# A change to a kernel

A Trainium2 kernel in Tile. Each change is traced through the code before it is run; then its result is given, and at the end why.

## The inputs

From the reference program:

~~~python
D_MODEL = 1024
BATCH = 1
SEQ = 1024
DEPTH = 2
A_HEADS = 4
A_DK = 128
A_DV = 128
A_KD = A_HEADS * A_DK
A_WIDTH = A_HEADS * A_DV
A_CHUNK = 64
B_Q_HEADS = 8
B_KV_HEADS = 2
B_HEAD_DIM = 64
B_WIDTH = B_Q_HEADS * B_HEAD_DIM
B_KV_WIDTH = B_KV_HEADS * B_HEAD_DIM
WINDOW = 128
ROPE_DIM = B_HEAD_DIM // 4
ROPE_THETA = 500000.0
AB_IN_WIDTH = 2 * A_KD + 2 * A_WIDTH + B_WIDTH + 2 * B_KV_WIDTH
AB_OUT_WIDTH = A_WIDTH + B_WIDTH
POOL_WINDOWS = (2, 4, 8, 16)
POOL_GROUPS = 4
POOL_GROUP = D_MODEL // POOL_GROUPS
D_FF = 2816
CONV_WIDTH = 3
N_EVEN = (DEPTH + 1) // 2
N_ODD = DEPTH // 2
ALPHA = (2.0 * DEPTH) ** 0.25
BETA = (8.0 * DEPTH) ** -0.25
LN_EPS = 1e-5
RMS_EPS = 1e-6
kernel_name = "hybrid_hgrn2_swa_pool_convffn_deepnorm"
F32 = jnp.float32
_drawn_inputs = setup_inputs
def setup_inputs(seed: int = 0) -> dict:
    key = jax.random.key(seed)
    ks = jax.random.split(key, 20)
    n = jax.random.normal
    D = D_MODEL
    x = n(ks[0], (BATCH, SEQ, D), F32)
    c = n(ks[1], (BATCH, D), F32)
    offs = jax.random.randint(ks[2], (BATCH, 1), 0, 4096, dtype=jnp.int32)
    positions = offs + jnp.arange(SEQ, dtype=jnp.int32)[None, :]
    ada_w = n(ks[3], (DEPTH, D, 6 * D), F32) * D ** -0.5
    ada_b = 0.02 * n(ks[4], (DEPTH, 6 * D), F32)
    ln_g = 1.0 + 0.02 * n(ks[5], (DEPTH, 2, D), F32)
    ln_b = 0.02 * n(ks[6], (DEPTH, 2, D), F32)
    ab_w_in = n(ks[7], (N_EVEN, D, AB_IN_WIDTH), F32) * D ** -0.5
    ab_w_out = n(ks[8], (N_EVEN, AB_OUT_WIDTH, D), F32) * (AB_OUT_WIDTH ** -0.5 * BETA)
    hgrn_lb_raw = 0.5 * n(ks[9], (N_EVEN, A_KD), F32)
    hgrn_norm_g = 1.0 + 0.02 * n(ks[10], (N_EVEN, A_DV), F32)
    attn_sinks = 0.5 * n(ks[11], (N_EVEN, B_Q_HEADS), F32)
    pool_w = n(ks[12], (N_ODD, POOL_GROUPS, POOL_GROUP, POOL_GROUP), F32) * (POOL_GROUP ** -0.5 * BETA)
    pool_scale = 1.0 + 0.02 * n(ks[13], (N_ODD, D), F32)
    ffn_w_up = n(ks[14], (DEPTH, D, 2 * D_FF), F32) * D ** -0.5
    ffn_conv_w = n(ks[15], (DEPTH, CONV_WIDTH, D_FF), F32) * CONV_WIDTH ** -0.5
    ffn_conv_b = 0.02 * n(ks[16], (DEPTH, D_FF), F32)
    ffn_w_down = n(ks[17], (DEPTH, D_FF, D), F32) * (D_FF ** -0.5 * BETA)
    return {"x": x, "c": c, "positions": positions, "ada_w": ada_w, "ada_b": ada_b,
            "ln_g": ln_g, "ln_b": ln_b, "ab_w_in": ab_w_in, "ab_w_out": ab_w_out,
            "hgrn_lb_raw": hgrn_lb_raw, "hgrn_norm_g": hgrn_norm_g, "attn_sinks": attn_sinks,
            "pool_w": pool_w, "pool_scale": pool_scale, "ffn_w_up": ffn_w_up,
            "ffn_conv_w": ffn_conv_w, "ffn_conv_b": ffn_conv_b, "ffn_w_down": ffn_w_down}
def setup_inputs(seed=0):
    import zlib
    import numpy as np
    out = dict(_drawn_inputs(seed))
    spreads = {}
    factors = {'ada_b': 2.831,
     'hgrn_norm_g': 25.859,
     'attn_sinks': 34.689,
     'pool_scale': 23.691,
     'ffn_conv_b': 8.0}
    for name, (base, spread) in spreads.items():
        noise = np.random.default_rng([zlib.crc32(name.encode()), seed]).standard_normal(out[name].shape)
        drawn = base * np.exp(spread * noise) if base else spread * noise
        out[name] = __import__('jax').numpy.asarray(drawn.astype(out[name].dtype))
    for name, factor in factors.items():
        out[name] = (out[name] * factor).astype(out[name].dtype)
    return out
~~~

## The kernel

This version passes the check below. Parts that the changes do not touch are left out, as marked.

~~~python
from contextlib import ExitStack
import numpy as np
import concourse.bass as bass
import concourse.tile as tile
from concourse import mybir
from concourse._compat import with_exitstack
F32 = mybir.dt.float32
F32R = mybir.dt.float32r
I32 = mybir.dt.int32
U8 = mybir.dt.uint8
AF = mybir.ActivationFunctionType
ALU = mybir.AluOpType
PSUM = bass.MemoryType.PSUM
P = 128
D = 1024
T = 1024
NH = 2
HT = T // NH
NT = HT // P
KT = D // P
FF = 2816
FT = FF // P
CHUNKS = ((0, 8), (8, 8), (16, 6))
HK = KT // 2
FP = FT // 2
DEPTH = 2
ALPHA = (2.0 * DEPTH) ** 0.25
LN_EPS = 1e-5
RMS_EPS = 1e-6
LEVELS = (1, 2, 4, 8, 16, 32, 64)
NEG = -1.0e30
TWO_PI = 2.0 * np.pi
INV_2PI = float(np.float32(1.0 / TWO_PI))
MAGIC = 12582912.0
C1 = 6.28125
C2 = float(np.float32(np.float16(TWO_PI - C1)))
C3 = float(np.float32(TWO_PI - C1 - C2))
PI_F = 3.1415925
T2_BUFS = 25
B4_BUFS = 10
A4_BUFS = 16
R_SWA = 1
R_HEAD = 0.9
R_NP = 3
WS_BUFS = 4
WH_BUFS = 4
AHEAD = 2
KEEP = 5
PIN = 1
EARLY = (16, 22)
EARLY_CONV = (0, 12)
FILL = 0.65
HEADS_Q = (0, 4, 1, 5, 2, 6, 3, 7)
@with_exitstack
def trunk(ctx: ExitStack, tc: tile.TileContext, a: dict, out: bass.AP):
    nc = tc.nc
    V, S, PE = nc.vector, nc.scalar, nc.tensor
    cp = ctx.enter_context(tc.tile_pool(name="cp", bufs=1))
    wp = ctx.enter_context(tc.tile_pool(name="wp", bufs=1))
    hp = ctx.enter_context(tc.tile_pool(name="hp", bufs=A4_BUFS))
    dp = ctx.enter_context(tc.tile_pool(name="dp", bufs=1, space=bass.MemoryType.DRAM))
    tp = ctx.enter_context(tc.tile_pool(name="tp", bufs=1))
    sp = ctx.enter_context(tc.tile_pool(name="sp", bufs=1))
    pm = ctx.enter_context(tc.tile_pool(name="pm", bufs=4, space=PSUM))
    pa = ctx.enter_context(tc.tile_pool(name="pa", bufs=4, space=PSUM))
    def t2(name, w=HT):
        return tp.tile([P, HT + 16], F32, tag="t2", name=name, bufs=T2_BUFS)[:, :w]
    def b4(name):
        return tp.tile([P, 1024], F32, tag="b4", name=name, bufs=B4_BUFS)
    def sm(shape, name, bufs=4, dt=F32):
        return sp.tile(shape, dt, tag=name, name=name, bufs=bufs)
    def mm(name):
        return pm.tile([P, 512], F32, tag="mm", name=name)
    def ax(name):
        return pa.tile([P, 512], F32, tag="ax", name=name)
    def col(t, i):
        return t[:, i : i + 1]
    active = []
    def start(gen, rate):
        active.append([gen, rate, 0])
        return gen
    def tick():
        for item in list(active):
            item[2] += item[1]
            while item[2] >= 1:
                item[2] -= 1
                with ExitStack() as order:
                    for i in behind:
                        order.enter_context(tc.issue_after(i.ins))
                    over = next(item[0], active) is active
                if over:
                    active.remove(item)
                    break
    def finish(gen=None, keep=0):
        if gen is not None:
            for _ in gen:
                pass
            active[:] = [x for x in active if x[0] is not gen]
        else:
            while len(active) > keep:
                for _ in active.pop(0)[0]:
                    pass
    def load(name, shape, dt=F32, src=None):
        t = cp.tile(shape, dt, tag=name, name=name)
        nc.sync.dma_start(t, a[name] if src is None else src)
        return t
    cb = load("c", [P, D], src=a["c"].broadcast_to([P, D]))
    S.activation(cb, cb, AF.Silu)
    adab = load("ada_bT", [P, 96])
    mean_f = t2("mean_f", P)
    V.memset(mean_f, 1.0 / D)
    mean_w = cp.tile([P, P], F32R, tag="mean_w", name="mean_w")
    S.copy(mean_w, mean_f)
    mean_c = mean_w[:, 0:1].bitcast(F32)
    mods = {
        (l, ch): cp.tile([P, KT], F32, tag=f"mod{l}{ch}", name=f"mod{l}{ch}")
        for l in range(DEPTH)
        for ch in range(6)
    }
    done = set()
    def ada_tile(l, ch, k):
        w = wp.tile([P, 1024], F32, tag="ws", name="adast", bufs=WS_BUFS)
        nc.sync.dma_start(w, a["ada_wT"][l, ch * KT + k])
        V.tensor_tensor_reduce(
            out=w, in0=w, in1=cb, scale=1.0, scalar=0.0, op0=ALU.mult, op1=ALU.add,
            accum_out=col(mods[l, ch], k),
        )
    def ada_bias(l, ch, k0=0, k1=KT):
        m = mods[l, ch][:, k0:k1]
        c0 = l * 48 + ch * KT
        V.tensor_tensor(m, m, adab[:, c0 + k0 : c0 + k1], ALU.add)
    def ada_iter():
        for l, ch in ((0, 2), (0, 4), (0, 3), (0, 5), (1, 1), (1, 0), (1, 2), (1, 4), (1, 3), (1, 5)):
            for k in range(KT):
                ada_tile(l, ch, k)
                if k == KT - 1:
                    ada_bias(l, ch)
                    done.add((l, ch))
                yield
    filler = ada_iter()
    pace = [FILL, 0]
    def fill():
        pace[1] += pace[0]
        while pace[1] >= 1:
            pace[1] -= 1
            next(filler, None)
    def need(*keys):
        while not all(k in done for k in keys):
            next(filler)
    def wgran(src, n=1024, hl=None):
        st = wp.tile([P, 1024], F32, tag="ws", name="wst", bufs=WS_BUFS)
        nc.sync.dma_start(st[:, :n], src)
        return parts(st, n, hl)
    def again(src, key, n, hl):
        if hl is None:
            t = wp.tile([P, 2, 1024], F32R, tag="wh", name="whl", bufs=WH_BUFS)
            hl = (t[:, 0, :], t[:, 1, :])
        nc.sync.dma_start(hl[1][:, :n].bitcast(F32), wlo[key])
        st = wp.tile([P, 1024], F32, tag="ws", name="wst", bufs=WS_BUFS)
        nc.sync.dma_start(st[:, :n], src)
        S.copy(hl[0][:, :n], st[:, :n])
        return hl
    wlo = {}
    def parts(st, n=1024, hl=None):
        if hl is None:
            t = wp.tile([P, 2, 1024], F32R, tag="wh", name="whl", bufs=WH_BUFS)
            hl = (t[:, 0, :], t[:, 1, :])
        made[:] = split(hl[0][:, :n], hl[1][:, :n], st[:, :n])
        return hl
    made = []
    behind = []
    worder = []
    for hf in range(NH):
        if hf:
            worder += [("w_tok", g, i) for i in range(2) for g in range(3)]
        for hd in range(4):
            if hf or hd:
                worder += [("w_feat", 2 * hd), ("w_feat", 2 * hd + 1)]
            worder += [("w_tok", 3 + hd, 0), ("w_tok", 3 + hd, 1)]
    for hf in range(NH):
        worder += [("w_out", j) for j in range(KT)]
    for l in range(DEPTH):
        worder += [("w_up", l, i) for i in range(EARLY[l])]
        worder += [("late", l, i) for i in range(EARLY[l])]
        worder += [("pair", l, i) for i in range(EARLY[l], FT)]
        for hf in range(NH):
            final = (l, hf) == (DEPTH - 1, NH - 1)
            for g in range(KT // 2):
                for c0, n in CHUNKS[:2] if final else CHUNKS:
                    worder += [("w_dn", l, hf, j, c0, n) for j in (2 * g, 2 * g + 1)]
            if final:
                worder += [("w_dn", l, hf, j, *CHUNKS[2]) for j in range(KT)]
    fetched = []
    splits = {}
    def stage(src):
        st = wp.tile([P, 1024], F32, tag="ws", name="wst", bufs=WS_BUFS)
        nc.sync.dma_start(st, src)
        return st
    def pair_weights(l, i, whole):
        wa, wb = stage(a["w_up"][l, i]), stage(a["w_up"][l, FT + i])
        a11, a12, a21, a22 = wa[:, :512], wa[:, 512:], wb[:, :512], wb[:, 512:]
        ga = parts(wa) if whole else None
        f = wp.tile([P, 1024], F32, tag="ws", name="wsum", bufs=WS_BUFS)
        V.tensor_tensor(f[:, :512], a21, a22, ALU.add)
        V.tensor_tensor(f[:, 512:], f[:, :512], a11, ALU.subtract)
        s4 = t2("s4")
        V.tensor_tensor(s4, a12, f[:, 512:], ALU.subtract)
        V.tensor_tensor(a21, a11, a21, ALU.subtract)
        gf = parts(f)
# ... lines 210 to 212 left out
        half = lambda g, i: tuple(x[:, i * 512 : (i + 1) * 512] for x in g)
        g = {"s1": half(gf, 0), "s2": half(gf, 1), "s3": half(gb, 0), "a22": half(gb, 1), "s4": gs}
        if whole:
            g |= {"a11": half(ga, 0), "a12": half(ga, 1)}
# ... lines 217 to 239 left out
    def weight(*key, ahead=AHEAD):
        while len(fetched) < ahead + 1 and worder:
            fetch()
        k, w = fetched.pop(0)
        assert k == key, (k, key)
        return w
    def split(hi, lo, src):
        return S.copy(hi, src), V.tensor_tensor(lo, src, hi.bitcast(F32), ALU.subtract)
    PASSES = ((0, 0), (0, 1), (1, 0))
    def gemm(ps, w, act, nk):
        n = nk * len(PASSES)
        i = 0
        for k in range(nk):
            for wi, hi in PASSES:
                PE.matmul(ps, w[wi][:, k * P : (k + 1) * P], act(k, hi), start=i == 0, stop=i == n - 1)
                i += 1
            if k == (nk + 2) // 3 - 1 or k == (2 * nk + 2) // 3 - 1:
                tick()
        fill()
    def rsqrt(v, n, name):
        y = sm([P, NT], name + "y")[:, :n]
        t = sm([P, NT], name + "t")[:, :n]
        V.tensor_scalar(y.bitcast(I32), v.bitcast(I32), 1, None, ALU.logical_shift_right)
        V.tensor_scalar(y.bitcast(I32), y.bitcast(I32), -1.0, float(0x5F3759DF), ALU.mult, ALU.add)
        for _ in range(3):
            V.scalar_tensor_tensor(t, y, -0.5, y, ALU.mult, ALU.mult)
            V.tensor_tensor(t, t, v, ALU.mult)
            V.scalar_tensor_tensor(y, t, 1.5, y, ALU.add, ALU.mult)
        return y
    def layer_norm(r, w=HT, s=None):
        if s is None:
            s = t2("lns")[:, :w]
            V.tensor_tensor(s, r[0], r[1], ALU.add)
# ... lines 273 to 276 left out
        mu = ax("mu")[:, :w]
        if w < HT:
            PE.matmul(mu, mean_w.bitcast(F32), s, start=True, stop=True)
        else:
# ... lines 281 to 313 left out
    def ln_vecs(i, l, sc, sh):
        g, b = lng[:, i * KT : (i + 1) * KT], lnb[:, i * KT : (i + 1) * KT]
        q = [cp.tile([P, KT], F32, tag=f"v{i}{z}", name=f"v{i}{z}") for z in range(4)]
        o = cp.tile([P, KT], F32, tag=f"v{i}o", name=f"v{i}o")
        V.tensor_scalar(o, mods[l, sc], 1.0, None, ALU.add)
        V.tensor_tensor(q[0], g, o, ALU.mult)
        V.tensor_tensor(q[1], b, o, ALU.mult)
        V.tensor_tensor(q[1], q[1], mods[l, sh], ALU.add)
        V.tensor_scalar(q[2], g, ALPHA, None, ALU.mult)
        V.tensor_scalar(q[3], b, ALPHA, None, ALU.mult)
        return q
    def modulate(n, j, sv, tv, hl, act=False, keep=None):
        hf = t2("hf")
        S.activation(hl[j][:, 0, :], n, AF.Identity, bias=col(tv, j), scale=col(sv, j))
        if act:
            S.activation(hf, n, AF.Identity, bias=col(tv, j), scale=col(sv, j))
        else:
            V.tensor_scalar(hf, n, col(sv, j), col(tv, j), ALU.mult, ALU.add)
        V.tensor_tensor(hl[j][:, 1, :], hf, hl[j][:, 0, :].bitcast(F32), ALU.subtract)
        if keep is not None:
            (nc.scalar if act else nc.sync).dma_start(keep, hf)
    def a4(name):
        return hp.tile([P, 1024], F32R, tag="a4", name=name)
    def two(t):
        return t.rearrange("p (two t) -> p two t", two=2)
    def hl8(name):
        return [two(a4(f"{name}_{j}")) for j in range(KT)]
    s0 = cp.tile([P, KT], F32, tag="s0", name="s0")
    t0 = mods[0, 0]
    h0 = [hl8("h0_0"), None]
    def load_h0(hf):
        for k in range(KT):
            x = t2("x0")
            nc.sync.dma_start(x, a["xT"][hf, k])
            modulate(x, k, s0, t0, h0[hf])
            yield
    def first_h0():
        for k in range(KT):
            for ch in (1, 0):
                ada_tile(0, ch, k)
                ada_bias(0, ch, k, k + 1)
            V.tensor_scalar(col(s0, k), col(mods[0, 1], k), 1.0, None, ALU.add)
            x = t2("x0")
            nc.sync.dma_start(x, a["xT"][0, k])
            modulate(x, k, s0, t0, h0[0], act=k > 0)
            yield
    def tok_products(ps, w, h, k, t, first, last):
        for pi, (wi, hi) in enumerate(PASSES):
            PE.matmul(
                ps[t // 2][:, (t % 2) * 256 : (t % 2 + 1) * 256],
                h[k][:, hi, t * P : (t + 1) * P],
                w[wi][:, (k % 4) * 256 : (k % 4 + 1) * 256],
                start=first and pi == 0 and t % 2 == 0,
                stop=last and pi == 2 and t % 2 == 1,
            )
    def swa_tiles(hf):
        z = [b4(f"z{g}_{hf}").rearrange("p (t c) -> p t c", t=NT) for g in range(3)]
        ps = [[mm("zt"), mm("zt")], [mm("zt"), ax("zt")], [ax("zt"), ax("zt")]]
        return z, ps
    def swa_copy(z, ps):
        for g in (0, 2, 1):
            for t in range(0, NT, 2):
                put = V.tensor_copy if t else S.copy
                put(z[g][:, t : t + 2, :], ps[g][t // 2].rearrange("p (t c) -> p t c", t=2))
# ... lines 378 to 392 left out
    def first_in():
        h = h0[0]
        z, ps = swa_tiles(0)
        pf = [mm("af"), ax("aq")]
        more = [(a4("w0"), a4("w0")) for i in range(4)]
        feed = first_h0()
# ... lines 399 to 426 left out
    def head_in(hd, hf, pf=None):
        h = h0[hf]
        act = lambda k, hi: h[k][:, hi, :]
        if pf is None:
            ps = mm("af")
            gemm(ps, weight("w_feat", 2 * hd), act, KT)
        else:
# ... lines 434 to 439 left out
        tick()
        if pf is None:
            ps = mm("aq")
            gemm(ps, weight("w_feat", 2 * hd + 1), act, KT)
        else:
# ... lines 445 to 451 left out
        for t in range(0, NT, 2):
            ps = mm("zt")
            for u in range(2):
                i = 0
# ... lines 456 to 478 left out
    icnt = cp.tile([P, 4, 16], F32, tag="icnt", name="icnt")
    nc.sync.dma_start(icnt, a["icnt"].broadcast_to([P, 4, 16]))
    lmask = cp.tile([P, 7 * 256], U8, tag="lmask", name="lmask")
    for i in range(2):
        st = wp.tile([P, 1024], F32, tag="ws", name="lmst", bufs=WS_BUFS)
# ... lines 484 to 488 left out
    nsink = cp.tile([P, 8], F32, tag="nsink", name="nsink")
    V.tensor_scalar(nsink, sink, -1.0, None, ALU.mult)
    raw = load("lb_raw", [P, 4])
    lb = cp.tile([P, 4], F32, tag="lb", name="lb")
    omlb = cp.tile([P, 4], F32, tag="omlb", name="omlb")
    lbr = cp.tile([P, 4], F32, tag="lbr", name="lbr")
# ... lines 495 to 501 left out
    posf = cp.tile([P, 8], F32, tag="posf", name="posf")
    V.tensor_copy(posf, posi)
    freq = load("freq", [P, 8], src=a["freq"].broadcast_to([P, 8]))
    ang = cp.tile([P, 8, 8], F32, tag="ang", name="ang")
    kk = cp.tile([P, 8, 8], F32, tag="kk", name="kk")
    sin = cp.tile([P, 8, 8], F32, tag="sin", name="sin")
    cos = cp.tile([P, 8, 8], F32, tag="cos", name="cos")
# ... lines 509 to 525 left out
    ob = {}
    og = {}
    kTs = {}
    zkv = {}
# ... lines 530 to 543 left out
    def mixer_swa(z, hf):
# ... lines 545 to 561 left out
        def queries(t):
            qp = ax("qp")
            for j in range(4):
                PE.transpose(qp[:, j * P : (j + 1) * P], z[j // 2][:, t, (j % 2) * P : (j % 2 + 1) * P], ident)
            qT = t2("qT")
            S.copy(qT, qp)
            return qT
        def scores(t, qT):
# ... lines 570 to 572 left out
            elif t == 0:
                srcs = [(0, 1, kTs[hf - 1][:, HT - P : HT]), (1, 1, kT[:, 0:P])]
            else:
                srcs = [(0, 2, kT[:, (t - 1) * P : (t + 1) * P])]
# ... lines 577 to 614 left out
            V.tensor_tensor(es, es, rs, ALU.add)
            V.reciprocal(es, es)
            for kv in range(2):
                for j in range(4):
                    V.tensor_scalar(
                        p[kv][:, j, lo:256], p[kv][:, j, lo:256], col(es, kv * 4 + j), None, ALU.mult
                    )
            return p
        def turn(t, kv, p):
            r = []
            for kb in (1,) if hf * NT + t == 0 else (0, 1):
                tpz = ax("tpz")
                for j in range(4):
                    PE.transpose(tpz[:, j * P : (j + 1) * P], p[:, j, kb * P : (kb + 1) * P], ident)
                pT = t2("pT")
                if kb:
                    V.tensor_copy(pT, tpz)
                else:
                    S.copy(pT, tpz)
                r.append((kv, kb, pT))
            return r
        def values(t, parts):
            op = ax("op")
            for kb in (0, 1):
                for kv, kb_, pT in parts:
                    if kb_ != kb:
                        continue
                    half, blk = (hf, t) if kb else (hf, t - 1) if t else (hf - 1, NT - 1)
                    vv = zkv[half][:, blk, kv * 64 : kv * 64 + 64]
                    PE.matmul(
                        op[kv * 64 : kv * 64 + 64, :], vv, pT, start=kb == 0 or len(parts) == 2, stop=kb == 1
                    )
            opv = op.rearrange("p (g q) -> p g q", g=4)
            for i in range(2):
                S.copy(o[i][:, :, t * P : (t + 1) * P], opv[:, 2 * i : 2 * i + 2, :])
        prev = None
        qT = queries(0)
        yield
        for t in range(NT):
            cur = yield from scores(t, qT)
            yield
            if prev is not None:
                parts = turn(t - 1, 0, prev[0])
                yield
                parts += turn(t - 1, 1, prev[1])
                yield
            if t < NT - 1:
                qT = queries(t + 1)
                yield
            if prev is not None:
                values(t - 1, parts)
                yield
            prev = cur
        parts = turn(NT - 1, 0, prev[0])
        yield
        parts += turn(NT - 1, 1, prev[1])
        yield
        yield
        values(NT - 1, parts)
        yield
    def mixer_head(st, hd, hf):
        f, K, q, Q, z = st
        tot = t2("tot")
        att = t2("att")
        def level(lhs, rhs):
            ps = ax("att")
            for c in range(NT):
                s = slice(c * P, (c + 1) * P)
                PE.matmul(ps[:, s], lhs[:, s], rhs[:, s], start=True, stop=True)
            return ps
        ps = level(K, q)
        V.tensor_tensor(
            att.rearrange("p (c t) -> p c t", c=NT),
            ps.rearrange("p (c t) -> p c t", c=NT),
            ident.unsqueeze(1).broadcast_to([P, NT, P]),
            ALU.mult,
        )
        yield
        cur, off = f, 0
        for li, m in enumerate(LEVELS):
            nb = HT // (2 * m)
            ps = level(K, Q)
            view = lambda t, i: t.rearrange("p (b two m) -> p b two m", two=2, m=m)[:, :, i, :]
            pr = cur.rearrange("p (b two) -> p b two", two=2)
            t_first, t_second = pr[:, :, 0:1], pr[:, :, 1:2]
            V.tensor_tensor(view(Q, 1), view(Q, 1), t_first.broadcast_to([P, nb, m]), ALU.mult)
            V.tensor_tensor(view(K, 0), view(K, 0), t_second.broadcast_to([P, nb, m]), ALU.mult)
            nxt = tot[:, off : off + nb]
            off += nb
            V.tensor_tensor(nxt.unsqueeze(2), t_first, t_second, ALU.mult)
            cur = nxt
            V.copy_predicated(
                view(att, 1),
                lmask[:, li * 256 : (li + 1) * 256].rearrange("p (b m) -> p b m", m=m),
                view(ps, 1),
            )
            yield
        kp = ax("ktp")
        for c in range(NT):
            PE.transpose(kp[:, c * P : (c + 1) * P], K[:, c * P : (c + 1) * P], ident)
        kt = q
        S.copy(kt, kp)
        yield
        yield
        up = ax("up")
        for c in range(NT):
            if hf == NH - 1 and c == NT - 1:
                continue
            PE.matmul(up[:, c * P : (c + 1) * P], kt[:, c * P : (c + 1) * P], z[:, c, 0:P], start=True, stop=True)
        st_in = [states.get(hd)]
        for c in range(NT):
            if hf == NH - 1 and c == NT - 1:
                continue
            new = cp.tile([P, P], F32, tag="st", name="st", bufs=10)
            if st_in[c] is None:
                V.tensor_copy(new, up[:, 0:P])
            else:
                V.scalar_tensor_tensor(new, st_in[c], col(cur, c), up[:, c * P : (c + 1) * P], ALU.mult, ALU.add)
            st_in.append(new)
        states[hd] = st_in[-1]
        yield
        op = ax("ho")
        for c in range(NT):
            s = slice(c * P, (c + 1) * P)
            PE.matmul(op[:, s], att[:, s], z[:, c, 0:P], start=True, stop=st_in[c] is None)
            if st_in[c] is not None:
                PE.matmul(op[:, s], Q[:, s], st_in[c], start=False, stop=True)
            if c == 1:
                yield
        ssq = sm([P, NT], "ssq", 2)
        junk = sm([P, P], "junk", 1)
        for c in range(NT):
            S.activation(junk, op[:, c * P : (c + 1) * P], AF.Square, accum_out=col(ssq, c))
        V.tensor_scalar(ssq, ssq, 1.0 / P, RMS_EPS, ALU.mult, ALU.add)
        y = rsqrt(ssq, NT, "rms")
        sg = f
        sgv = sg.rearrange("p (c t) -> p c t", c=NT)
        S.activation(sgv, z[:, :, P:256], AF.Sigmoid)
        V.tensor_tensor(sgv, sgv, z[:, :, P:256], ALU.mult)
        V.tensor_tensor(sgv, sgv, normg.unsqueeze(1).broadcast_to([P, NT, P]), ALU.mult)
        yield
        o = t2("og")
        og[hf, hd] = o
        for c in range(NT):
            s = slice(c * P, (c + 1) * P)
            V.scalar_tensor_tensor(o[:, s], op[:, s], col(y, c), sg[:, s], ALU.mult, ALU.mult)
        yield
    def join_head(hf, hd):
        o = o_hl[hf]
        ps = ax("ogT")
        for c in range(NT):
            s = slice(c * P, (c + 1) * P)
            PE.transpose(ps[:, s], og[hf, hd][:, s], ident)
        split(o[hd][:, 0, :], o[hd][:, 1, :], ps)
    def join_swa(hf):
        o = o_hl[hf]
        for i in range(2):
            for g in range(2):
                j = 4 + 2 * i + g
                split(o[j][:, 0, :], o[j][:, 1, :], ob[hf][i][:, g, :])
    def swa_chain(z, hf):
        yield from mixer_swa(z, hf)
        while o_hl[hf] is None:
            yield
        join_swa(hf)
        yield
    def head_chain(st, hd, hf):
        yield from mixer_head(st, hd, hf)
        yield
        while o_hl[hf] is None:
            yield
        join_head(hf, hd)
        yield
    rs_ = [None, None]
    def outproj(hf):
        o = o_hl[hf]
        need((0, 2))
        rs_[hf] = r = [t2(f"r{hf}_{j}") for j in range(KT)]
        for j in range(KT):
            nc.sync.dma_start(r[j], a["xT"][hf, j])
            S.activation(r[j], r[j], AF.Copy, scale=ALPHA)
            ps = mm("op")
            gemm(ps, weight("w_out", j), lambda k, hi: o[k][:, hi, :], KT)
            V.scalar_tensor_tensor(r[j], ps, col(mods[0, 2], j), r[j], ALU.mult, ALU.add)
            tick()
    uh = cp.tile([P, FT, 2], F32, tag="uh", name="uh")
    hs = {}
    vecs = {}
    def ffn_prep(l, hf):
        n = rs_[hf]
        if (l, 4) not in vecs:
            need((l, 4), (l, 3))
            vecs[l, 4] = ln_vecs(2 * l, l, 4, 3)
        sv, tv, av, bv = vecs[l, 4]
        h = hs[hf] = [None if hf and j < HK else two(a4(f"hf{l}{hf}_{j}")) for j in range(KT)]
        for j in range(KT):
            hsp[l, hf, j] = dram(f"h{l}{hf}{j}")
            rsp[l, hf, j] = dram(f"r{l}{hf}{j}")
            if h[j] is None:
                f = t2("hf")
                S.activation(f, n[j], AF.Identity, bias=col(tv, j), scale=col(sv, j))
                nc.scalar.dma_start(hsp[l, hf, j], f)
            else:
                modulate(n[j], j, sv, tv, h, act=j % 2 == 0, keep=hsp[l, hf, j])
            S.activation(n[j], n[j], AF.Identity, bias=col(bv, j), scale=col(av, j))
            nc.scalar.dma_start(rsp[l, hf, j], n[j])
            yield
            yield
    hsp, rsp, hid = {}, {}, {}
    def dram(name, w=HT):
        return dp.tile([P, w], F32, tag=name, name=name)
    def hidden(l, hf, i):
        if (l, hf, i // 2) not in hid:
            hid[l, hf, i // 2] = dram(f"g{l}{hf}{i // 2}", 2 * HT)
        return hid[l, hf, i // 2][:, (i % 2) * HT : (i % 2 + 1) * HT]
    def conv(l, i, u, first, last):
        uc = t2("uc")
        S.activation(uc, u, AF.Identity, bias=col(cvb[l], i), scale=col(cvw[l], 2 * FT + i))
        for sh in (1, 2):
            cw = col(cvw[l], (2 - sh) * FT + i)
            V.scalar_tensor_tensor(uc[:, sh:], u[:, : HT - sh], cw, uc[:, sh:], ALU.mult, ALU.add)
            if first is not None:
                V.scalar_tensor_tensor(
                    uc[:, 0:sh], first[:, 2 - sh : 2], cw, uc[:, 0:sh], ALU.mult, ALU.add
                )
        if last is not None:
            S.copy(last, u[:, HT - 2 : HT])
        S.activation(uc, uc, AF.Silu)
        return uc
    right = {}
    def forms(l):
        for nm in ("t1", "t2", "t4", "t3"):
            right[nm] = []
        def blocks(k):
            b = [t2("hb") for _ in range(4)]
            for t, (hf, k_) in zip(b, ((0, k), (1, k), (1, HK + k), (0, HK + k))):
                nc.sync.dma_start(t, hsp[l, hf, k_])
            return b
        nxt = blocks(0)
        yield
        for k in range(HK):
            b11, b12, b22, b21 = nxt
            if k < HK - 1:
                nxt = blocks(k + 1)
            yield
            V.tensor_tensor(b11, b12, b11, ALU.subtract)
            t = two(b4("t1").bitcast(F32R))
            split(t[:, 0, :], t[:, 1, :], b11)
            right["t1"].append((t[:, 0, :], t[:, 1, :]))
            yield
            V.tensor_tensor(b11, b22, b11, ALU.subtract)
            t = two(b4("t2").bitcast(F32R))
            split(t[:, 0, :], t[:, 1, :], b11)
            right["t2"].append((t[:, 0, :], t[:, 1, :]))
            yield
            V.tensor_tensor(b21, b21, b11, ALU.subtract)
            t = [t2("t4").bitcast(F32R) for _ in range(2)]
            split(t[0], t[1], b21)
            right["t4"].append(t)
            yield
            V.tensor_tensor(b12, b22, b12, ALU.subtract)
            t = two(a4("t3"))
            split(t[:, 0, :], t[:, 1, :], b12)
            right["t3"].append((t[:, 0, :], t[:, 1, :]))
            yield
    def product(ps, w, blk, start, stop):
        for k in range(HK):
            for pi, (wi, hi) in enumerate(PASSES):
                PE.matmul(
                    ps, w[wi][:, k * P : (k + 1) * P], blk[k][hi],
                    start=start and k == pi == 0, stop=stop and k == HK - 1 and pi == 2,
                    skip_group_check=True,
                )
            if k == 1:
                tick()
        fill()
        tick()
    def half_blocks(hf):
        b = [h if h is None else (h[:, 0, :], h[:, 1, :]) for h in hs[hf]]
        return b[:HK], b[HK:]
    kept = {}
    def early(l):
        b11, b21 = half_blocks(0)
        prev = None
        def end(q):
            i, w, x = q
            product(x, w[1], b21, False, True)
            if i < EARLY_CONV[l]:
                uc = t2("u1")
                S.copy(uc, x)
                S.copy(uh[:, i, :], uc[:, HT - 2 : HT])
            else:
                uc = conv(l, i, x, None, uh[:, i, :])
            kept[l, i, 1] = dram(f"e{l}{i}")
            nc.scalar.dma_start(kept[l, i, 1], uc)
        for i in range(EARLY[l]):
            g = weight("w_up", l, i, ahead=3)
            w = [tuple(z[:, q * 512 : (q + 1) * 512] for z in g) for q in range(2)]
            behind[:] = splits.get(("w_up", l, i + PIN), [])
            x, s1 = mm("px"), t2("s1")
            product(x, w[0], b11, True, True)
            S.copy(s1, x)
            kept[l, i, 0] = dram(f"s{l}{i}")
            nc.scalar.dma_start(kept[l, i, 0], s1)
            if prev is not None:
                end(prev)
            prev = i, w, x
        behind.clear()
        end(prev)
    def paired(l):
        b11, b21 = half_blocks(0)
        _, b22 = half_blocks(1)
        prev = None
        def load_kept(i):
            if i < EARLY[l]:
                t = t2("s1"), t2("u1")
                for q in range(2):
                    nc.sync.dma_start(t[q], kept[l, i, q])
                return t
        nxt = load_kept(0)
        def end1(q):
            i, w, y, z, u1, uc1, u2, v2 = q
            product(y, w["a22"], right["t4"], False, True)
            V.tensor_tensor(uc1, uc1, y, ALU.mult)
            nc.sync.dma_start(hidden(l, 0, i), uc1)
        def end2(q):
            i, w, y, z, u1, uc1, u2, v2 = q
            product(z, w["s4"], b22, False, True)
            V.tensor_tensor(u2, u2, z, ALU.add)
            uc2 = conv(l, i, u2, uh[:, i, :] if i < EARLY[l] else u1[:, HT - 2 : HT], None)
            V.tensor_tensor(uc2, uc2, v2, ALU.mult)
            nc.sync.dma_start(hidden(l, 1, i), uc2)
        for i in range(FT):
            late = i < EARLY[l]
            w = weight("late" if late else "pair", l, i, ahead=1)
            x, y, z = None if late else mm("px"), mm("py"), ax("pz")
            u2, v2 = t2("u2"), t2("v2")
            if late:
                s1, u1 = nxt
                nxt = load_kept(i + 1)
                S.copy(y, s1)
            else:
                u1 = t2("u1")
                product(x, w["a11"], b11, True, True)
                S.copy(y, x)
                if prev is not None:
                    end1(prev)
            product(y, w["s2"], right["t2"], False, True)
            S.copy(u2, y)
            if prev is not None:
                (end1 if late else end2)(prev)
            product(z, w["s1"], right["t1"], True, True)
            S.copy(v2, z)
            if late:
                if prev is not None:
                    end2(prev)
            else:
                product(x, w["a12"], b21, False, True)
                S.copy(u1, x)
            product(y, w["s3"], right["t3"], False, True)
            V.tensor_tensor(v2, v2, y, ALU.add)
            uc1 = u1 if late and i >= EARLY_CONV[l] else conv(l, i, u1, None, None)
            prev = i, w, y, z, u1, uc1, u2, v2
        end1(prev)
        end2(prev)
    gated = {}
    def down(l, hf):
        need((l, 5))
        final = (l, hf) == (DEPTH - 1, NH - 1)
        g = gated.setdefault((l, hf), [])
        nxt = gated.setdefault((l, hf + 1), [])
        def load_hidden(g=g, hf=hf):
            kp = len(g)
            st = stage(hid[l, hf, kp])
            g.append(parts(st, 1024, (a4("gh"), a4("gl")) if kp < 8 else tuple(b4("gt").bitcast(F32R) for _ in "hl")))
        def act(k, hi, q0=0, q1=HT):
            return g[k // 2][hi][:, (k % 2) * HT + q0 : (k % 2) * HT + q1]
        n = rs_[hf] = [t2(f"r{l}{hf}_{j}") for j in range(KT)]
        for j0 in range(0, KT, 2):
            ps = [mm("pd"), mm("pd")]
            for j in (j0, j0 + 1):
                nc.sync.dma_start(n[j], rsp[l, hf, j])
            last_k = CHUNKS[1 if final else 2]
            for c0, nk in CHUNKS[:2] if final else CHUNKS:
                w = [weight("w_dn", l, hf, j, c0, nk) for j in (j0, j0 + 1)]
                for k in range(c0, c0 + nk):
                    while len(g) < min(FP, k // 2 + 3):
                        load_hidden()
                    for jj in range(2):
                        for pi, (wi, hi) in enumerate(PASSES):
                            PE.matmul(
                                ps[jj], w[jj][wi][:, (k - c0) * P : (k - c0 + 1) * P], act(k, hi),
                                start=k == pi == 0, stop=k == sum(last_k) - 1 and pi == 2,
                            )
                    tick()
                    if k % 4 == 3:
                        fill()
                    if hf == 0 and j0 == KT - 2 and k % 2:
                        load_hidden(nxt, 1)
            for jj, j in enumerate((j0, j0 + 1)):
                V.scalar_tensor_tensor(n[j], ps[jj], col(mods[l, 5], j), n[j], ALU.mult, ALU.add)
        if not final:
            return
        c0, nk = CHUNKS[2]
        while len(g) < FP:
            load_hidden()
        wd = []
        for q0, q1 in ((0, HT // 2), (HT // 2, HT)):
            s = t2("lnt")[:, : q1 - q0]
            for j in range(KT):
                ps = mm("pd")
                if q0 == 0:
                    wd.append(weight("w_dn", l, hf, j, c0, nk, ahead=1))
                gemm(ps[:, : q1 - q0], wd[j], lambda k, hi: act(c0 + k, hi, q0, q1), nk)
                V.scalar_tensor_tensor(
                    n[j][:, q0:q1], ps[:, : q1 - q0], col(mods[l, 5], j), n[j][:, q0:q1], ALU.mult, ALU.add
                )
                if j == 1:
                    V.tensor_tensor(s, n[0][:, q0:q1], n[1][:, q0:q1], ALU.add)
                elif j > 1:
                    V.tensor_tensor(s, s, n[j][:, q0:q1], ALU.add)
                tick()
            start(last(hf, q0, q1, s), 100)
    hh = cp.tile([P, KT, 16], F32, tag="hh", name="hh")
    gps = cp.tile([P, KT], F32, tag="gps", name="gps")
    def pool_mix(hf):
        n = rs_[hf]
        if "pool" not in vecs:
            need((1, 1), (1, 0), (1, 2))
            vecs["pool"] = ln_vecs(1, 1, 1, 0)
            V.tensor_tensor(gps, pscale, mods[1, 2], ALU.mult)
        sv, tv, av, bv = vecs["pool"]
        W = HT + 16
        wg = None
        for gi in range(4):
            w = 2 << gi
            o = []
            for j in (2 * gi, 2 * gi + 1):
                he = t2("he", W)
                if hf == 0:
                    V.memset(he[:, 0:16], 0.0)
                else:
                    V.tensor_copy(he[:, 0:16], hh[:, j, :])
                S.activation(he[:, 16:], n[j], AF.Identity, bias=col(tv, j), scale=col(sv, j))
                if hf < NH - 1:
                    V.tensor_copy(hh[:, j, :], he[:, HT : HT + 16])
                S.activation(n[j], n[j], AF.Identity, bias=col(bv, j), scale=col(av, j))
                yield
                cur = he
                step = 1
                while step < w:
                    b = 16 - (w - 2 * step)
                    nx = t2("he2", W)
                    V.tensor_tensor(nx[:, b:], cur[:, b:], cur[:, b - step : W - step], ALU.add)
                    cur = nx
                    step *= 2
                    yield
                if hf == 0:
                    V.tensor_tensor(cur[:, 16:32], cur[:, 16:32], icnt[:, gi, :], ALU.mult)
                V.scalar_tensor_tensor(cur[:, 16:], cur[:, 16:], 1.0 / w, he[:, 16:], ALU.mult, ALU.subtract)
                t = two(b4("po").bitcast(F32R))
                split(t[:, 0, :], t[:, 1, :], cur[:, 16:])
                o.append(t)
                yield
            if gi % 2 == 0:
                wg = wgran(a["pool_w"][gi // 2])
            yield
            for u in range(2):
                ps = ax("pp")
                i = 0
                for k in range(2):
                    for wi, hi in PASSES:
                        b = (gi % 2) * 512 + k * 256 + u * P
                        PE.matmul(ps, wg[wi][:, b : b + P], o[k][:, hi, :], start=i == 0, stop=i == 5)
                        i += 1
                j = 2 * gi + u
                V.scalar_tensor_tensor(n[j], ps, col(gps, j), n[j], ALU.mult, ALU.add)
                yield
    def between(hf):
        yield from layer_norm(rs_[hf])
        yield from pool_mix(hf)
        yield from layer_norm(rs_[hf])
        yield from ffn_prep(1, hf)
    def last(hf, t0=0, t1=HT, s=None):
        r = [x[:, t0:t1] for x in rs_[hf]]
        yield from layer_norm(r, t1 - t0, s)
        for j in range(KT):
            i = 3 * KT + j
            if t1 == HT and s is not None and j % 2:
                V.tensor_scalar(r[j], r[j], col(lng, i), col(lnb, i), ALU.mult, ALU.add)
            else:
                S.activation(r[j], r[j], AF.Identity, bias=col(lnb, i), scale=col(lng, i))
            queue = nc.scalar if t1 - t0 < HT and t1 == HT and j % 2 else nc.sync
            queue.dma_start(out[j, :, hf * HT + t0 : hf * HT + t1], r[j])
            yield
    def norm_prep(hf):
        yield from layer_norm(rs_[hf])
        yield from ffn_prep(0, hf)
    def rest(gen, l):
        yield from gen
        yield from forms(l)
    h0[1] = hl8("h0_1")
    a_gens, b_gens = [], []
    for hf, gens in enumerate((a_gens, b_gens)):
        if hf:
            z_swa = swa_in(hf)
        gens.append(start(swa_chain(z_swa, hf), R_SWA))
        if hf == 0:
            start(load_h0(1), 0.5)
        for hd in range(4):
            st = head_in(hd, hf, pf if hf == hd == 0 else None)
            gens.append(start(head_chain(st, hd, hf), R_HEAD))
        o_hl[hf] = hl8(f"o_{hf}")
    for g in a_gens:
        finish(g)
    outproj(0)
    for g in b_gens:
        finish(g)
    pa_ = start(norm_prep(0), R_NP)
# ... lines 1134 to 1137 left out
    for l in range(DEPTH):
# ... lines 1139 to 1143 left out
        down(l, 0)
        pa_ = start(last(0) if l == DEPTH - 1 else between(0), 2)
        down(l, 1)
        finish(pa_)
# ... lines 1148 to 1150 left out
def _layout(i):
    c = np.ascontiguousarray
    f = {}
    x = i["x"][0]
    f["xT"] = c(x.T.reshape(KT, P, NH, HT).transpose(2, 0, 1, 3))
    f["c"] = c(i["c"].reshape(1, D))
    f["ada_wT"] = c(i["ada_w"].transpose(0, 2, 1).reshape(DEPTH, 48, P, D))
# ... lines 1158 to 1188 left out
    for m in LEVELS:
        b = np.arange(P // (2 * m))
        on = (s[:, None] // (2 * m) == b[None, :]) & (s[:, None] % (2 * m) < m)
        masks.append(np.tile(np.repeat(on[:, :, None], m, axis=2).reshape(P, 64), (1, NT)))
# ... lines 1193 to 1200 left out
def kernel(**inputs):
# ... lines 1202 to 1205 left out
    aps = {
        k: nc.dram_tensor(f"in_{k}", v.shape, mybir.dt.from_np(v.dtype), kind="ExternalInput").ap()
        for k, v in arrays.items()
    }
    out = nc.dram_tensor("out_x", (KT, P, T), F32, kind="ExternalOutput").ap()
# ... lines 1211 to 1216 left out
~~~

## The check

Each version is built for the chip and then run in the instruction-level simulator with its race detector on. The run must end, and the outputs must be finite and agree with the reference within bounds. A version can fail by a data race, a semaphore race, a deadlock, NaN or inf, wrong values, a read of memory that it has not written, or a refusal by the build. The simulator fills memory that was never written with NaN and refuses most reads of bytes that still belong to an earlier tile. Tile gives a tile its slot at its first write; tiles of one tag take their slots in the order in which the code first writes them, while other ready work may be reordered; a deadlock over slots is found when the kernel is built.

## Change 1, to the kernel above

~~~diff
--- before.py
+++ after.py
@@ -36,7 +36,8 @@
 C2 = float(np.float32(np.float16(TWO_PI - C1)))
 C3 = float(np.float32(TWO_PI - C1 - C2))
 PI_F = 3.1415925
-T2_BUFS = 25
+T2_BUFS = 19
+E2_BUFS = 6
 B4_BUFS = 10
 A4_BUFS = 16
 R_SWA = 1
@@ -65,6 +66,8 @@
     pa = ctx.enter_context(tc.tile_pool(name="pa", bufs=4, space=PSUM))
     def t2(name, w=HT):
         return tp.tile([P, HT + 16], F32, tag="t2", name=name, bufs=T2_BUFS)[:, :w]
+    def e2(name):
+        return tp.tile([P, HT], F32, tag="e2", name=name, bufs=E2_BUFS)
     def b4(name):
         return tp.tile([P, 1024], F32, tag="b4", name=name, bufs=B4_BUFS)
     def sm(shape, name, bufs=4, dt=F32):
@@ -753,7 +756,7 @@
         V.tensor_tensor(sgv, sgv, z[:, :, P:256], ALU.mult)
         V.tensor_tensor(sgv, sgv, normg.unsqueeze(1).broadcast_to([P, NT, P]), ALU.mult)
         yield
-        o = t2("og")
+        o = e2("og")
         og[hf, hd] = o
         for c in range(NT):
             s = slice(c * P, (c + 1) * P)
@@ -789,7 +792,7 @@
     def outproj(hf):
         o = o_hl[hf]
         need((0, 2))
-        rs_[hf] = r = [t2(f"r{hf}_{j}") for j in range(KT)]
+        rs_[hf] = r = [(t2 if hf or j >= 6 else e2)(f"r{hf}_{j}") for j in range(KT)]
         for j in range(KT):
             nc.sync.dma_start(r[j], a["xT"][hf, j])
             S.activation(r[j], r[j], AF.Copy, scale=ALPHA)
@@ -827,8 +830,9 @@
         if (l, hf, i // 2) not in hid:
             hid[l, hf, i // 2] = dram(f"g{l}{hf}{i // 2}", 2 * HT)
         return hid[l, hf, i // 2][:, (i % 2) * HT : (i % 2 + 1) * HT]
-    def conv(l, i, u, first, last):
-        uc = t2("uc")
+    def conv(l, i, u, first, last, uc=None):
+        if uc is None:
+            uc = t2("uc")
         S.activation(uc, u, AF.Identity, bias=col(cvb[l], i), scale=col(cvw[l], 2 * FT + i))
         for sh in (1, 2):
             cw = col(cvw[l], (2 - sh) * FT + i)
@@ -900,18 +904,18 @@
             i, w, x = q
             product(x, w[1], b21, False, True)
             if i < EARLY_CONV[l]:
-                uc = t2("u1")
+                uc = e2("u1")
                 S.copy(uc, x)
                 S.copy(uh[:, i, :], uc[:, HT - 2 : HT])
             else:
-                uc = conv(l, i, x, None, uh[:, i, :])
+                uc = conv(l, i, x, None, uh[:, i, :], e2("uc"))
             kept[l, i, 1] = dram(f"e{l}{i}")
             nc.scalar.dma_start(kept[l, i, 1], uc)
         for i in range(EARLY[l]):
             g = weight("w_up", l, i, ahead=3)
             w = [tuple(z[:, q * 512 : (q + 1) * 512] for z in g) for q in range(2)]
             behind[:] = splits.get(("w_up", l, i + PIN), [])
-            x, s1 = mm("px"), t2("s1")
+            x, s1 = mm("px"), e2("s1")
             product(x, w[0], b11, True, True)
             S.copy(s1, x)
             kept[l, i, 0] = dram(f"s{l}{i}")
@@ -927,7 +931,7 @@
         prev = None
         def load_kept(i):
             if i < EARLY[l]:
-                t = t2("s1"), t2("u1")
+                t = e2("s1"), e2("u1")
                 for q in range(2):
                     nc.sync.dma_start(t[q], kept[l, i, q])
                 return t
@@ -989,7 +993,7 @@
             g.append(parts(st, 1024, (a4("gh"), a4("gl")) if kp < 8 else tuple(b4("gt").bitcast(F32R) for _ in "hl")))
         def act(k, hi, q0=0, q1=HT):
             return g[k // 2][hi][:, (k % 2) * HT + q0 : (k % 2) * HT + q1]
-        n = rs_[hf] = [t2(f"r{l}{hf}_{j}") for j in range(KT)]
+        n = rs_[hf] = [(t2 if hf or j >= 6 else e2)(f"r{l}{hf}_{j}") for j in range(KT)]
         for j0 in range(0, KT, 2):
             ps = [mm("pd"), mm("pd")]
             for j in (j0, j0 + 1):
~~~

### Trace

**Step 1. The hunks.**
- `T2_BUFS` falls from 25 to 19; `E2_BUFS = 6` is new.
- `e2(name)`: new tag "e2" in `tp`, `[P, HT]` F32, 6 slots.
- `mixer_head`: `og` moves from t2 to e2.
- `outproj`: for half 0, r0_0 to r0_5 are e2, and r0_6 and r0_7 are t2; half 1 is all t2.
- `conv`: optional destination `uc`.
- `early`: `u1`, `uc` and `s1` move to e2.
- `load_kept`: both tiles move to e2.
- `down`: for half 0, six of the eight r tiles are e2; half 1 is all t2.

No PSUM tag, semaphore or index changes.

**Step 2. Space and shapes.** A t2 tile takes 528 * 4 = 2112 bytes per partition and an e2 tile 512 * 4 = 2048. Before: 25 * 2112 = 52800. After: 19 * 2112 + 6 * 2048 = 52416. The total shrinks. All moved tiles were used at width HT = 512 (only `he`/`he2` ask for W = 528, and they stay in t2). `e2` returns the whole tile, and `og[hf, hd][:, s]` and `uc[:, HT - 2 : HT]` slice it as before. Shapes close.

**Step 3. Operands and `conv`.** The e2 tiles are F32 in SBUF, used by the same instructions on the same engines. In `early` the conv branch passes `e2("uc")` as the sixth argument; its first access is `S.activation(uc, u, ...)`, a full write. `s1` is written by `S.copy(s1, x)` and `u1` by `S.copy(uc, x)` before they are stored. `load_kept` fills both tiles by DMA before they are read. No byte is read before it is written.

**Step 4. `early` and `paired` in six slots.** In `early`, each `s1`, `u1` or `uc` dies once its store to DRAM lands, and nothing later in code holds it, so these rotate. In `paired`, a late trip i holds `nxt` (two tiles), its own `s1` until `S.copy(y, s1)`, its own `u1`, and, from `i > EARLY_CONV[l]`, the previous `uc1 = u1` until `end1(prev)`. At the moment `load_kept(i + 1)` is coded, the live ones are s1(i), u1(i), u1(i-1) and the two new: five of six. That closes by count, if no r tile sits in e2 then; `norm_prep(0)` is the point that frees them for layer 0, and lines 1134 to 1143, which place it relative to `early`, are left out in part.

**Step 5. `outproj(0)` against the second half's heads.** The driver does: for hf = 1, hd = 3, `head_in(3, 1)`, then `start(head_chain(...), R_HEAD)`, then `o_hl[1] = hl8(...)`, then `finish(g)` over `a_gens`, then `outproj(0)`, then `finish(g)` over `b_gens`, and only then `pa_ = start(norm_prep(0), R_NP)`. So half 1's chains advance inside `outproj(0)` while the r0 tiles are being taken. Where does og[1,3] land in the e2 order?

Yields of `mixer_head`: call 1 ends after the `ident` multiply; calls 2 to 8 are the seven levels; call 9 ends after `S.copy(kt, kp)`; call 10 is the bare second yield; call 11 ends after the states; call 12 ends at `if c == 1: yield`; call 13 ends after the `sg` multiplies; call 14 does `o = e2("og")` and writes it.

Each tick adds 0.9, so n ticks give at most floor(0.9 n) calls. Fifteen ticks give 13 (13.5); sixteen give 14 (14.4). Rounding in the sum could only matter near whole values, such as tick 10, and leaves tick 15 short of 14.

Between this chain's `start` and `outproj(0)` there is no tick: `finish(gen)` runs only the named generator, and `hl8` only makes tiles. `need((0, 2))` advances `filler`, not `active`.

**Step 6. Ticks in `outproj(0)`.** `gemm` with nk = 8 ticks at k = 2 and k = 5, and the loop ticks once more: three per j. After j = 0 there are 3, after j = 4 there are 15. Trip j = 5 begins with `nc.sync.dma_start(r[j], a["xT"][hf, j])`, the first write of r0_5, before its gemm. Tick 16 is in that gemm at k = 2. Hence the e2 order ends r0_0, ..., r0_5, with og[1,3] coded after r0_5. Earlier og tiles may lie between the r tiles; each is freed by its own `join_head`, and none alters that all six r tiles precede og[1,3].

**Step 7. Can a slot come free for og[1,3]?** All six r tiles are live: they are read and rewritten after `outproj(0)` by `norm_prep(0)`, that is `layer_norm(rs_[hf])` and then `ffn_prep`, whose `nc.scalar.dma_start(rsp[l, hf, j], n[j])` is their last use. With E2_BUFS = 6, og[1,3] needs one of them released, so it must wait for instructions that stand later in the code.

Could the scheduler move that later work ahead? `layer_norm` takes `mu = ax("mu")`. The tag "ax" has four slots whose tiles are first written in code order. `head_chain` runs `join_head(hf, hd)` after the og write, with `ps = ax("ogT")` first written by `PE.transpose(ps[:, s], og[hf, hd][:, s], ident)`. The loop `for g in b_gens: finish(g)` guarantees that this ogT is coded before `norm_prep(0)` starts, so mu follows ogT in the ax order.

The cycle: og[1,3] waits for an r0 tile's release; the release waits for `layer_norm` of half 0; that waits for mu; mu waits behind ogT; ogT's transpose reads og[1,3]. Lines left out of `layer_norm` (273 to 276 and 281 to 313) do not undo the quoted mu allocation. Nothing in the cycle can move.

**Step 8. Why the former version does not show it.** There og and r shared 25 t2 slots, so eight long-lived r tiles still left slots for og. The split makes the six long-lived tiles equal the whole tag.

**Step 9. The other places.** In `down(l, 0)` six e2 tiles are taken while `paired`'s last e2 tiles have readers already coded, so these drain. `between(0)` and `last(0)` use no e2, and `finish(pa_)` ends them after `down(l, 1)`. In `down(l, 1)` t2 holds 8 r tiles plus two of half 0, leaving 9 for `he`, `he2`, `hf` and the layer norm's temporaries; no shortage appears in the printed lines.

**Step 10. Weighing.** Storage, initialisation and operand rules hold, and slot reuse is ordered by Tile, so no race or wrong value is forecast. The one fault is the slot cycle of step 7: it follows from the trip counts and code order on every schedule, and is met when the kernel is built. The forecast is a deadlock over the e2 slots at og[1,3].

Verdict before the run: it deadlocks (chance of passing: 4 in 100).

### Result

The version deadlocked.

~~~text
DeadlockException: Deadlock detected!
Tile og_4599 (needed by I-4600, InstTensorScalarPtr from kernel.py::763) is waiting for a slot of tag 'e2' of pool 'tp' (bufs=6); all of that tag's slots are held by r0_0_4199, r0_1_4200, r0_2_4201, r0_3_4202, r0_4_4203, r0_5_4204.
Tile whl_4830 (needed by I-4831, InstTensorCopy from kernel.py::250) is waiting for a slot of tag 'wh' of pool 'wp' (bufs=4); all of that tag's slots are held by whl_4635, whl_4671, whl_4712, whl_4763.
Tile wst_5091 (needed by I-5092, InstDMACopy from kernel.py::155) is waiting for a slot of tag 'ws' of pool 'wp' (bufs=4); all of that tag's slots are held by wst_4828, wst_4892, wst_4986, wst_5058.
If the tiles on a line above must be live at the same time, raise bufs= for their tag or give some of them another tag.
  line 1215, in kernel: with tile.TileContext(nc) as tc:
~~~

## Trying a fix

Step 7 found this fault: the message's first line has og_4599 waiting for an e2 slot (bufs=6) while r0_0 to r0_5 hold all six. A repair can leave og[1,3] one slot inside `outproj(0)`; sending r0_5 to t2 does so at unchanged space.

~~~diff
--- before.py
+++ after.py
@@ -793,5 +793,5 @@
         o = o_hl[hf]
         need((0, 2))
-        rs_[hf] = r = [(t2 if hf or j >= 6 else e2)(f"r{hf}_{j}") for j in range(KT)]
+        rs_[hf] = r = [(t2 if hf or j >= 5 else e2)(f"r{hf}_{j}") for j in range(KT)]
         for j in range(KT):
             nc.sync.dma_start(r[j], a["xT"][hf, j])
~~~

Five r0 tiles leave one e2 slot, which og[1,2] frees by its own join before og[1,3] is written. The space of the t2 and e2 tags stays 52416 bytes. The new risk is t2: three r0 tiles instead of two among 19 slots, beside the last chains and then r1. r0_5 is first written after tick 15, when the earlier chains have mostly ended, and `norm_prep(0)` likely frees it before the last r1 tiles. The left-out temporaries are the remaining doubt. Chance of passing: 83 in 100.

The patched version passed the check.

The run confirms that one e2 slot left beside the r0 tiles ends the deadlock and that 19 t2 slots hold; the patched version was not run on a chip. The patch cures the fault and gives up one tile of the move: r0_5 is in t2 again. "the message's first line has og_4599" is false: that line reads "Deadlock detected!", and og_4599 is on the next. That `norm_prep(0)` frees r0_5 before the last r1 tiles was a guess at left-out lines.

## Why change 1 failed

The rule comes from the account of Tile under "The check": tiles of one tag are first written in code order, and each takes its slot at its first write. At each first write a tag therefore needs one slot for the tile being written, besides one for every earlier tile still in use at that point whose release is coded later and cannot come forward. Before the change og and r shared one tag with 25 slots, so the long-lived tiles never filled it.

On a chip. The build stops while the instructions are being ordered, so no program exists and nothing reaches a chip.

The trace in hindsight. Steps 5 to 7 decided it, and their counts hold: three ticks per j, 15 ticks giving 13 calls, 16 giving 14. One phrase of step 9 misleads: "`between(0)` and `last(0)` use no e2". They allocate none, but both work on `rs_[0]`, six of whose eight tiles are e2 after `down(l, 0)`.

Step 6's count assumes no tick from `fetch`, which `weight` calls and which is left out; step 7 leans on the partly unprinted body of `layer_norm`. The message confirms the six holders, but neither the "ax" link nor the head that the waiting tile belongs to. The waits for "wh" and "ws" went unforeseen. The patched version settles that six e2 slots suffice for `early`, `paired` and `down`, and also for `outproj(0)` once it takes five of them.

To carry over. When tiles move into a small tag of their own, count the long-lived ones against its slots. Then check whether any code, a generator still running included, first-writes another tile of that tag before the code that releases them.
